# Ordering of the MLA rotary step between token tiles on the vector engine

A Trainium2 kernel in raw Bass, reviewed for correctness before it was run.

## The reference

~~~python
import math
import jax, jax.numpy as jnp
from jax import lax
import numpy as np
D_MODEL = 1024
BATCH = 1
SEQ = 512
DEPTH = 1
CHUNK = 64
EPS = 1e-6
NEG = -1e30
SWA_HEADS = 8
SWA_KV_HEADS = 2
SWA_HEAD_DIM = 64
SWA_WINDOW = 128
SWA_WINDOW_CHUNKS = SWA_WINDOW // CHUNK
MLA_HEADS = 8
MLA_Q_RANK = 256
MLA_KV_RANK = 128
MLA_NOPE_DIM = 64
MLA_ROPE_DIM = 32
MLA_V_DIM = 64
MLA_Q_BLOCK = 128
ROPE_THETA = 10000.0
SWA_Q_COLS = SWA_HEADS * SWA_HEAD_DIM
SWA_KV_COLS = SWA_KV_HEADS * SWA_HEAD_DIM
IN_COLS = SWA_Q_COLS + 2 * SWA_KV_COLS + MLA_Q_RANK + MLA_KV_RANK + MLA_ROPE_DIM
D_MIX = SWA_HEADS * SWA_HEAD_DIM + MLA_HEADS * MLA_V_DIM
PEER_HEADS = 8
PEER_N_KEYS = 128
PEER_N_EXPERTS = PEER_N_KEYS * PEER_N_KEYS
PEER_KEY_DIM = 128
PEER_TOPK = 16
PEER_TOKEN_BLOCK = 128
kernel_name = "hybrid_swa_mla_peer_adaln_block"
def rms_norm(x, g):
    xf = x.astype(jnp.float32)
    y = xf * lax.rsqrt(jnp.mean(xf * xf, axis=-1, keepdims=True) + EPS)
    return (y * g.astype(jnp.float32)).astype(x.dtype)
def rope(x, positions):
    d = x.shape[-1]
    freqs = ROPE_THETA ** (-jnp.arange(0, d, 2, dtype=jnp.float32) / d)
    ang = positions.astype(jnp.float32)[..., None] * freqs
    cos = jnp.cos(ang)[:, :, None, :]
    sin = jnp.sin(ang)[:, :, None, :]
    xf = x.astype(jnp.float32)
    x1, x2 = xf[..., : d // 2], xf[..., d // 2:]
    return jnp.concatenate([x1 * cos - x2 * sin, x1 * sin + x2 * cos], axis=-1).astype(x.dtype)
def alibi_slopes(n_heads):
    return jnp.exp2(-8.0 * jnp.arange(1, n_heads + 1, dtype=jnp.float32) / n_heads)
def swa_mixer(q, k, v, positions, q_norm, k_norm, sinks):
    B, S = q.shape[0], q.shape[1]
    NC = S // CHUNK
    G = SWA_HEADS // SWA_KV_HEADS
    W = SWA_WINDOW_CHUNKS
    q = rms_norm(q, q_norm).astype(jnp.float32) * (SWA_HEAD_DIM ** -0.5)
    k = rms_norm(k, k_norm).astype(jnp.float32)
    qc = q.reshape(B, NC, CHUNK, SWA_KV_HEADS, G, SWA_HEAD_DIM)
    def band(t):
        tc = t.reshape((B, NC, CHUNK) + t.shape[2:])
        pad = [(0, 0), (W - 1, 0)] + [(0, 0)] * (tc.ndim - 2)
        tp = jnp.pad(tc, pad)
        return jnp.concatenate([tp[:, j:j + NC] for j in range(W)], axis=2)
    kb = band(k)
    vb = band(v.astype(jnp.float32))
    pb = band(positions)
    scores = jnp.einsum('bcqkgd,bcskd->bckgqs', qc, kb)
    pq = positions.reshape(B, NC, CHUNK)
    dist = jnp.abs(pq[..., :, None] - pb[..., None, :]).astype(jnp.float32)
    slopes = alibi_slopes(SWA_HEADS).reshape(SWA_KV_HEADS, G)
    scores = scores - slopes[None, None, :, :, None, None] * dist[:, :, None, None]
    key_chunk = jnp.arange(NC)[:, None] - (W - 1) + jnp.arange(W * CHUNK)[None, :] // CHUNK
    valid = key_chunk >= 0
    scores = jnp.where(valid[None, :, None, None, None, :], scores, NEG)
    sink = sinks.astype(jnp.float32).reshape(SWA_KV_HEADS, G)[None, None, :, :, None, None]
    m = jnp.maximum(jnp.max(scores, axis=-1, keepdims=True), sink)
    p = jnp.exp(scores - m)
    denom = jnp.sum(p, axis=-1, keepdims=True) + jnp.exp(sink - m)
    o = jnp.einsum('bckgqs,bcskd->bcqkgd', p / denom, vb)
    return o.reshape(B, S, SWA_HEADS * SWA_HEAD_DIM)
def mla_mixer(c_q, c_kv, k_rope, positions, q_a_norm, kv_a_norm, w_uq, w_ukv, q_norm, k_norm):
    B, S = c_q.shape[0], c_q.shape[1]
    H = MLA_HEADS
    q = (rms_norm(c_q, q_a_norm) @ w_uq).reshape(B, S, H, MLA_NOPE_DIM + MLA_ROPE_DIM)
    q = jnp.concatenate([q[..., :MLA_NOPE_DIM], rope(q[..., MLA_NOPE_DIM:], positions)], axis=-1)
    kv = (rms_norm(c_kv, kv_a_norm) @ w_ukv).reshape(B, S, H, MLA_NOPE_DIM + MLA_V_DIM)
    k_nope, v = kv[..., :MLA_NOPE_DIM], kv[..., MLA_NOPE_DIM:]
    kr = rope(k_rope[:, :, None, :], positions)
    k = jnp.concatenate([k_nope, jnp.broadcast_to(kr, (B, S, H, MLA_ROPE_DIM))], axis=-1)
    q = rms_norm(q, q_norm).astype(jnp.float32) * ((MLA_NOPE_DIM + MLA_ROPE_DIM) ** -0.5)
    k = rms_norm(k, k_norm).astype(jnp.float32)
    v = v.astype(jnp.float32)
    outs = []
    for i in range(S // MLA_Q_BLOCK):
        start, end = i * MLA_Q_BLOCK, (i + 1) * MLA_Q_BLOCK
        s = jnp.einsum('bqhd,bkhd->bhqk', q[:, start:end], k[:, :end])
        q_chunk = (start + jnp.arange(MLA_Q_BLOCK)) // CHUNK
        k_chunk = jnp.arange(end) // CHUNK
        s = jnp.where(k_chunk[None, :] <= q_chunk[:, None], s, NEG)
        p = jax.nn.softmax(s, axis=-1)
        outs.append(jnp.einsum('bhqk,bkhd->bqhd', p, v[:, :end]))
    return jnp.concatenate(outs, axis=1).reshape(B, S, H * MLA_V_DIM)
def peer_ffn(h, w_query, sub_keys, u_table, v_table):
    B, S, D = h.shape
    T = B * S
    K = PEER_TOPK
    xt = h.reshape(T, D)
    q = (xt @ w_query).reshape(T, PEER_HEADS, 2, PEER_KEY_DIM // 2).astype(jnp.float32)
    s = jnp.einsum('thpd,hpnd->thpn', q, sub_keys.astype(jnp.float32))
    s_top, i_top = lax.top_k(s, K)
    cand = (s_top[:, :, 0, :, None] + s_top[:, :, 1, None, :]).reshape(T, PEER_HEADS, K * K)
    best, bi = lax.top_k(cand, K)
    ia, ib = bi // K, bi % K
    e = (jnp.take_along_axis(i_top[:, :, 0], ia, axis=-1) * PEER_N_KEYS
         + jnp.take_along_axis(i_top[:, :, 1], ib, axis=-1))
    g = jax.nn.softmax(best, axis=-1).astype(h.dtype)
    def block_fn(args):
        xb, eb, gb = args
        a = jax.nn.gelu(jnp.einsum('tkd,td->tk', u_table[eb], xb), approximate=False)
        return jnp.einsum('tk,tkd->td', gb * a, v_table[eb])
    nb = T // PEER_TOKEN_BLOCK
    y = lax.map(block_fn, (xt.reshape(nb, PEER_TOKEN_BLOCK, D),
                           e.reshape(nb, PEER_TOKEN_BLOCK, PEER_HEADS * K),
                           g.reshape(nb, PEER_TOKEN_BLOCK, PEER_HEADS * K)))
    return y.reshape(B, S, D)
def hybrid_layer(x, c, positions, w_ada, b_ada, norm1_g, norm2_g, w_in,
                 swa_q_norm, swa_k_norm, swa_sinks, mla_q_a_norm, mla_kv_a_norm,
                 mla_w_uq, mla_w_ukv, mla_q_norm, mla_k_norm, w_out,
                 peer_w_query, peer_sub_keys, peer_u, peer_v):
    B, S, D = x.shape
    ada = c @ w_ada + b_ada
    shift1, scale1, gate1, shift2, scale2, gate2 = [t[:, None, :] for t in jnp.split(ada, 6, axis=-1)]
    h = rms_norm(x, norm1_g) * (1.0 + scale1) + shift1
    z = h @ w_in
    o0 = SWA_Q_COLS
    o1 = o0 + SWA_KV_COLS
    o2 = o1 + SWA_KV_COLS
    o3 = o2 + MLA_Q_RANK
    o4 = o3 + MLA_KV_RANK
    q_a = z[..., :o0].reshape(B, S, SWA_HEADS, SWA_HEAD_DIM)
    k_a = z[..., o0:o1].reshape(B, S, SWA_KV_HEADS, SWA_HEAD_DIM)
    v_a = z[..., o1:o2].reshape(B, S, SWA_KV_HEADS, SWA_HEAD_DIM)
    out_a = swa_mixer(q_a, k_a, v_a, positions, swa_q_norm, swa_k_norm, swa_sinks)
    out_b = mla_mixer(z[..., o2:o3], z[..., o3:o4], z[..., o4:], positions,
                      mla_q_a_norm, mla_kv_a_norm, mla_w_uq, mla_w_ukv, mla_q_norm, mla_k_norm)
    mix = jnp.concatenate([out_a, out_b], axis=-1).astype(x.dtype) @ w_out
    x = x + gate1 * mix
    h2 = rms_norm(x, norm2_g) * (1.0 + scale2) + shift2
    x = x + gate2 * peer_ffn(h2, peer_w_query, peer_sub_keys, peer_u, peer_v)
    return x
def setup_inputs(seed: int = 0) -> dict:
    key = jax.random.key(seed)
    ks = jax.random.split(key, 24)
    f32 = jnp.float32
    L = DEPTH
    def nrm(k, shape, scale):
        return jax.random.normal(k, shape, f32) * scale
    def gain(k, shape):
        return 1.0 + 0.05 * jax.random.normal(k, shape, f32)
    x = jax.random.normal(ks[0], (BATCH, SEQ, D_MODEL), f32)
    c = jax.random.normal(ks[1], (BATCH, D_MODEL), f32)
    positions = (jnp.arange(SEQ, dtype=jnp.int32)[None, :]
                 + jax.random.randint(ks[2], (BATCH, 1), 0, 1024, dtype=jnp.int32))
    return {
        'x': x,
        'c': c,
        'positions': positions,
        'w_ada': nrm(ks[3], (L, D_MODEL, 6 * D_MODEL), 0.5 * D_MODEL ** -0.5),
        'b_ada': nrm(ks[4], (L, 6 * D_MODEL), 0.02),
        'norm1_g': gain(ks[5], (L, D_MODEL)),
        'norm2_g': gain(ks[6], (L, D_MODEL)),
        'w_in': nrm(ks[7], (L, D_MODEL, IN_COLS), D_MODEL ** -0.5),
        'swa_q_norm': gain(ks[8], (L, SWA_HEAD_DIM)),
        'swa_k_norm': gain(ks[9], (L, SWA_HEAD_DIM)),
        'swa_sinks': nrm(ks[10], (L, SWA_HEADS), 1.0),
        'mla_q_a_norm': gain(ks[11], (L, MLA_Q_RANK)),
        'mla_kv_a_norm': gain(ks[12], (L, MLA_KV_RANK)),
        'mla_w_uq': nrm(ks[13], (L, MLA_Q_RANK, MLA_HEADS * (MLA_NOPE_DIM + MLA_ROPE_DIM)), MLA_Q_RANK ** -0.5),
        'mla_w_ukv': nrm(ks[14], (L, MLA_KV_RANK, MLA_HEADS * (MLA_NOPE_DIM + MLA_V_DIM)), MLA_KV_RANK ** -0.5),
        'mla_q_norm': gain(ks[15], (L, MLA_NOPE_DIM + MLA_ROPE_DIM)),
        'mla_k_norm': gain(ks[16], (L, MLA_NOPE_DIM + MLA_ROPE_DIM)),
        'w_out': nrm(ks[17], (L, D_MIX, D_MODEL), D_MIX ** -0.5),
        'peer_w_query': nrm(ks[18], (L, D_MODEL, PEER_HEADS * PEER_KEY_DIM), D_MODEL ** -0.5),
        'peer_sub_keys': nrm(ks[19], (L, PEER_HEADS, 2, PEER_N_KEYS, PEER_KEY_DIM // 2), (PEER_KEY_DIM // 2) ** -0.5),
        'peer_u': nrm(ks[20], (L, PEER_N_EXPERTS, D_MODEL), D_MODEL ** -0.5),
        'peer_v': nrm(ks[21], (L, PEER_N_EXPERTS, D_MODEL), PEER_HEADS ** -0.5),
    }
def reference(x, c, positions, w_ada, b_ada, norm1_g, norm2_g, w_in,
              swa_q_norm, swa_k_norm, swa_sinks, mla_q_a_norm, mla_kv_a_norm,
              mla_w_uq, mla_w_ukv, mla_q_norm, mla_k_norm, w_out,
              peer_w_query, peer_sub_keys, peer_u, peer_v):
    for l in range(DEPTH):
        x = hybrid_layer(x, c, positions, w_ada[l], b_ada[l], norm1_g[l], norm2_g[l], w_in[l],
                         swa_q_norm[l], swa_k_norm[l], swa_sinks[l], mla_q_a_norm[l], mla_kv_a_norm[l],
                         mla_w_uq[l], mla_w_ukv[l], mla_q_norm[l], mla_k_norm[l], w_out[l],
                         peer_w_query[l], peer_sub_keys[l], peer_u[l], peer_v[l])
    return x
_drawn_inputs = setup_inputs
def setup_inputs(seed=0):
    import zlib
    import numpy as np
    out = dict(_drawn_inputs(seed))
    spreads = {}
    factors = {'norm1_g': 4.591,
     'swa_q_norm': 6.842,
     'swa_k_norm': 7.026,
     'mla_q_a_norm': 8.0,
     'mla_kv_a_norm': 4.289,
     'mla_q_norm': 8.0,
     'mla_k_norm': 8.0,
     'norm2_g': 5.47}
    for name, (base, spread) in spreads.items():
        noise = np.random.default_rng([zlib.crc32(name.encode()), seed]).standard_normal(out[name].shape)
        drawn = base * np.exp(spread * noise) if base else spread * noise
        out[name] = __import__('jax').numpy.asarray(drawn.astype(out[name].dtype))
    for name, factor in factors.items():
        out[name] = (out[name] * factor).astype(out[name].dtype)
    return out
~~~

## The kernel before

This version failed with a data race:

~~~text
RaceCondition: Single-core race (core 0)
WRITE(ropet_95) without proper synchronization with prior op READ(ropet_95) which is DVE instruction #185, but this WRITE is only synchronized with DVE instructions through #184.
Prior Instruction I-14850 : DVE TensorTensor wait:S[dve_step]>=109 out=[dt.float32@m_late_65_set+80:[[3072, 128], [96, 16], [1, 16]]] in=[dt.float32@ropet_95_set+512:[[768, 128], [1, 256]], dt.float32@ropet_95_set:[[768, 128], [1, 256]]] op=AluOpType.add  update:S[m_roped]++1
Current Instruction I-14852 : DVE TensorTensor wait:S[m_built]>=4 out=[dt.float32@ropet_95_set:[[768, 128], [1, 256]]] in=[dt.float32@m_late_65_set+1600:[[3072, 128], [96, 16], [1, 16]], dt.float32@trig_83_set+96:[[128, 128], [0, 16], [1, 16]]] op=AluOpType.mult 
~~~

Parts that the change does not touch are left out, as marked.

~~~python
import concourse.bass as bass
from concourse import mybir
from concourse.alu_op_type import AluOpType as ALU
from contextlib import ExitStack
F32 = mybir.dt.float32
F32R = mybir.dt.float32r
I32 = mybir.dt.int32
U32 = mybir.dt.uint32
ACT = mybir.ActivationFunctionType
X = mybir.AxisListType.X
P = 128
D = 1024
T = 512
KD = D // P
TT = T // P
EPS = 1e-6
NEG = -1e30
SH, SKV, SD = 8, 2, 64
SG = SH // SKV
MH, NOPE, ROPE, VD = 8, 64, 32, 64
QK = NOPE + ROPE
QRANK, KVRANK = 256, 128
IN_COLS = SH * SD + 2 * SKV * SD + QRANK + KVRANK + ROPE
Z_K = SH * SD
Z_V = Z_K + SKV * SD
Z_CQ = Z_V + SKV * SD
Z_CKV = Z_CQ + QRANK
Z_KR = Z_CKV + KVRANK
ROPE_THETA = 10000.0
PH, NK, KTOP, PD = 8, 128, 16, 64
NT = NK
HB = 4
CH = 512
DOT_BANKS = (7, 0)
TORD = (3, 0, 1, 2)
ND = TT - 1
TD = ND * P
SLOTS = PH * KTOP
S0, SEARCH, BUILD, GP = 16, 18, P // (2 * HB), 8
NROWS = 5
MASKED = 1e33
PW = 260
PI2_A, PI2_B, PI2_C = 6.28125, 0.0019350051879882812, 3.019916050e-07
ROUND = 12582912.0
def slope(h):
    return 2.0 ** (-8.0 * (h + 1) / SH)
def build(nc, xT, c, positions, position_cols, w_ada, b_ada, norm1_g, norm2_g, w_in, swa_q_norm, swa_k_norm,
# ... lines 48 to 50 left out
    with ctx:
        def sem(name):
            return ctx.enter_context(nc.semaphore(name))
        BASE = 16512
        END = 229344
# ... lines 56 to 148 left out
        ps = ctx.enter_context(nc.psum_tensor("ps", [P, 8, 512], F32))
        ada_ps = ps[:, 7, 0:6 * KD]
        gates = nc.dram_tensor("gates", (NT, P, TD - P), F32).ap()
        gelus = nc.dram_tensor("gelus", (NT, P, TD), F32).ap()
        keys = nc.dram_tensor("keys", (TT, P, 2 * PH * NK), F32).ap()
# ... lines 154 to 184 left out
        m_built = sem("m_built")
        m_roped = sem("m_roped")
        m_sq = sem("m_sq")
        m_var = sem("m_var")
# ... lines 189 to 276 left out
        NSMALL = 12
        units = [("s", b, kv, j) for b in range(TT) for kv in range(SKV) for j in (0, 2)] + \
                [("m", b, h, 0) for b in range(TT) for h in range(MH)]
        NU = len(units)
# ... lines 281 to 303 left out
        FILL, PER_BUILD = 4, 2
# ... lines 305 to 315 left out
        NGROUPS = ND * 2 * BUILD
# ... lines 317 to 428 left out
        def _(act):
# ... lines 430 to 502 left out
            def square_heads(tt):
                act.wait_ge(m_roped, tt + 1)
                nc.scalar.activation(msq, heads(tt), ACT.Square).then_inc(m_sq, 1)
            def root_heads(tt):
# ... lines 507 to 913 left out
                product(ps[:, h % 4, :], ("query", 1), (h % 4) * P, lambda k: h2hi[:, :, k, :], lambda k: h2lo[:, :, k, :]).then_inc(qp_ps, 1)
                if h == 6:
                    modulation(11)
            pe.wait_ge(qp_ps, PH)
            pe.sem_inc(chunk_used[slot[place["query", 1]][0]], 1)
            pe.wait_ge(sk_in, 16)
            def key_scores(tt):
                for h in range(PH):
                    if tt == 0:
                        pe.wait_ge(qp_sb, h + 1)
                    for half in range(2):
                        rows_ = slice(PD * half, PD * (half + 1))
                        last = nc.tensor.matmul(ps[:, 4 * (1 - tt % 2) + 2 * half + h // 4, (h % 4) * P:(h % 4 + 1) * P],
                                                qpT[rows_, h, TORD[tt] * P:(TORD[tt] + 1) * P], skT[rows_, h, :], start=True, stop=True)
                last.then_inc(key_ps, 1)
            for tt in range(TT):
                if tt == 0:
                    pe.wait_ge(ada_read, 1)
                if tt >= 2:
                    pe.wait_ge(s_copied, tt - 1)
                key_scores(tt)
            pe.wait_ge(h2_split, KD)
            pe.wait_ge(s_copied, TT - 1)
            pe.wait_ge(identr_ready, 1)
            for k in range(KD):
                out = x_tok[:, k * P:(k + 1) * P]
                nc.tensor.matmul(out, h2hi[:, TT - 1, k, :], identr[:], start=True, stop=False)
                last = nc.tensor.matmul(out, h2lo[:, TT - 1, k, :], identr[:], start=False, stop=True)
            last.then_inc(x_tok_ready, 1)
            def dot(n):
                pe.wait_ge(u_lo, n + 1)
                pe.wait_ge(gelu_done, n + 1)
                out = ps[:, DOT_BANKS[n % 2], 0:TD]
                for k in range(KD):
                    cols = slice(k * P, (k + 1) * P)
                    nc.tensor.matmul(out, hi[n % 3][:, cols], h2hi[:, 0:ND, k, :], start=(k == 0), stop=False)
                    nc.tensor.matmul(out, hi[n % 3][:, cols], h2lo[:, 0:ND, k, :], start=False, stop=False)
                    last = nc.tensor.matmul(out, lo[n % 3][:, cols], h2hi[:, 0:ND, k, :], start=False, stop=(k == KD - 1))
                last.then_inc(a_ps, 1)
            def token_gates(p, i, half):
                q = group(p, i, half)
                pe.wait_ge(oh_ready, q + 1)
                pe.wait_ge(ohw_ready, q + 1)
                pe.wait_ge(g_sb, q + 1)
                for t in range(HB):
                    last = nc.tensor.matmul(ps[:, 2 + half, t * P:(t + 1) * P], ohJ[half][:, t, :], ohW[half][:, t, :],
                                            start=True, stop=True)
                last.then_inc(oh_used, 1)
            def turn_slots(p):
                pe.wait_ge(ijw_ready, p)
                for f in range(3):
                    last = nc.tensor.transpose(ps[:, 6, f * P:(f + 1) * P], IJW[:, f, :, :], ident[:])
                last.then_inc(ijw_ps, 1)
            for n in range(NT):
                if n in building:
                    p, i = building[n]
                    if i == 0:
                        turn_slots(p)
                    dot(n)
                    for half in range(2):
                        token_gates(p, i, half)
                else:
                    dot(n)
            def mix(n):
                m = NT + n
                pe.wait_ge(v_lo, n + 1)
                pe.wait_ge(c_lo, n + 1)
                if n == 0:
                    pe.wait_ge(g_sb, NGROUPS + 2)
                for d in (1, 2, 3, 6, 7, 4, 5, 0) if n == 0 else range(KD):
                    if n == 0 and d == 7:
                        pe.wait_ge(gelu_done, NT + 1)
                    if n == 0 and d == 4:
                        pe.wait_ge(row_used, SLOTS)
                    if n == 0 and d == 0:
                        pe.wait_ge(gelu_done, NT + 2)
                    cols = slice(d * P, (d + 1) * P)
                    out = ps[:, d, 0:TD]
                    nc.tensor.matmul(out, hi[m % 3][:, cols], chi[n % 4][:], start=(n == 0), stop=False)
                    nc.tensor.matmul(out, hi[m % 3][:, cols], clo[n % 4][:], start=False, stop=False)
                    last = nc.tensor.matmul(out, lo[m % 3][:, cols], chi[n % 4][:], start=False, stop=False)
                last.then_inc(y_ps, 1)
            for n in range(NT - 3):
                mix(n)
            pe.wait_ge(v_lo, NT)
            pe.wait_ge(c_lo, NT)
            for d in range(KD):
                cols = slice(d * P, (d + 1) * P)
                out = ps[:, d, 0:TD]
                for n in range(NT - 3, NT):
                    m = NT + n
                    nc.tensor.matmul(out, hi[m % 3][:, cols], chi[n % 4][:], start=False, stop=False)
                    nc.tensor.matmul(out, hi[m % 3][:, cols], clo[n % 4][:], start=False, stop=False)
                    nc.tensor.matmul(out, lo[m % 3][:, cols], chi[n % 4][:], start=False, stop=(n == NT - 1))
                pe.wait_ge(row_used, 2 * SLOTS)
                nc.tensor.transpose(ps[:, d, TD:T], y_tok[:, cols], ident[:]).then_inc(y_ps, 1)
        @block.vector
        def _(dve):
            steps = [0]
            def settled(ins):
                steps[0] += 1
                ins.then_inc(dve_step, 1)
                dve.wait_ge(dve_step, steps[0])
            tt_ = nc.vector.tensor_tensor
            def reverse(rstd, sd):
                dve.wait_ge(sd, 1)
                settled(nc.vector.reciprocal(rstd, rstd))
            def modulate(j):
                n = place["ada", j]
                order = prepared.index(j)
                at, before = slot[n]
                dve.wait_ge(chunk_in[at], 16 * (before + 1))
                if order >= 2:
                    dve.wait_ge(ada_done, ada_order.index(prepared[order - 2]) + 1)
                sums = acc(j)
                settled(nc.vector.tensor_scalar(sums, chunk(n)[:, 0, :], cT[:, 0:1], None, ALU.mult))
                for k in range(1, KD):
                    settled(nc.vector.scalar_tensor_tensor(out=sums, in0=chunk(n)[:, k, :], scalar=cT[:, k:k + 1],
                                                           in1=sums, op0=ALU.mult, op1=ALU.add))
                dve.sem_inc(chunk_used[at], 1)
                dve.sem_inc(acc_done, 1)
            def modulation(piece, chunks_done):
                dve.wait_ge(ada_done, chunks_done)
                cols = slice(piece * KD, (piece + 1) * KD)
                settled(tt_(ada[:, cols], ada_ps[:, cols], b_cols[:, cols], ALU.add))
            dve.wait_ge(c_in, 16)
            modulate(prepared[0])
            reverse(rstd1, sd1)
            for j in prepared[1:3]:
                modulate(j)
            dve.wait_ge(small_in, 16 * NSMALL)
            modulation(1, 4)
            settled(nc.vector.scalar_tensor_tensor(out=gs[:], in0=ada[:, KD:2 * KD], scalar=1.0, in1=g1[:],
                                                   op0=ALU.add, op1=ALU.mult))
            modulation(0, 4)
            for k in range(KD):
                nc.vector.scalar_tensor_tensor(out=hT[:, k, :], in0=res[:, k, :], scalar=gs[:, k:k + 1], in1=rstd1,
                                               op0=ALU.mult, op1=ALU.mult).then_inc(h_scaled, 1)
            for f in range(ROPE // 2):
                last = nc.vector.memset(freq[:, f:f + 1], ROPE_THETA ** (-2.0 * f / ROPE))
            settled(last)
            tt_(g_mla[:, 0, :], g_mla[:, 0, :], g_mla[:, 1, :], ALU.mult)
            settled(tt_(g_swa[:, 0, :], g_swa[:, 0, :], g_swa[:, SH, :], ALU.mult))
            nc.vector.tensor_scalar(g_mla[:, 0, :], g_mla[:, 0, :], QK ** -0.5, None, ALU.mult)
            settled(nc.vector.tensor_scalar(g_swa[:, 0, :], g_swa[:, 0, :], SD ** -0.5, None, ALU.mult))
            nc.vector.tensor_copy(g_swa[:, 1:SKV, :], g_swa[:, 0, :].unsqueeze(1).to_broadcast([P, SKV - 1, SD]))
            nc.vector.tensor_copy(posk, posk_i)
            settled(nc.vector.tensor_copy(posqf[:], posq[:]))
            for sc in range(2):
                settled(tt_(ang[:, :, sc, :], posqf[:].unsqueeze(2).to_broadcast([P, TT, ROPE // 2]),
                            freq[:].unsqueeze(1).to_broadcast([P, TT, ROPE // 2]), ALU.mult))
                nc.vector.tensor_scalar(turns[:, :, sc, :], ang[:, :, sc, :], 0.15915494309189535,
                                        0.25 if sc == 0 else 0.0, ALU.mult, ALU.add)
            settled(nc.vector.memset(sm[:], 0.0))
            settled(nc.vector.tensor_scalar(turns, turns, ROUND, None, ALU.add))
            settled(nc.vector.tensor_scalar(turns, turns, ROUND, None, ALU.subtract))
            for part in (PI2_A, PI2_B, PI2_C):
                settled(nc.vector.scalar_tensor_tensor(out=ang.rearrange("p t s f -> p (t s f)"),
                                                       in0=turns.rearrange("p t s f -> p (t s f)"), scalar=-part,
                                                       in1=ang.rearrange("p t s f -> p (t s f)"), op0=ALU.mult, op1=ALU.add))
            settled(nc.vector.tensor_scalar(ang[:, :, 0, :], ang[:, :, 0, :], 1.5707963267948966, None, ALU.add))
            nc.vector.tensor_scalar(ang, ang, 3.1415925, -3.1415925, ALU.min, ALU.max).then_inc(ang_ready, 1)
            for b in range(TT):
                k0 = 0 if b else P
                settled(nc.vector.tensor_scalar(distm[:, b, k0:256], posk[:, (b - 1) * P + k0:(b + 1) * P],
                                                posqf[:, b:b + 1], None, ALU.subtract))
                settled(nc.vector.scalar_tensor_tensor(out=distm[:, b, k0:256], in0=distm[:, b, k0:256], scalar=-1.0,
                                                       in1=distm[:, b, k0:256], op0=ALU.mult, op1=ALU.max))
                if b:
                    nc.vector.memset(distm[0:64, b, 0:64], MASKED)
                    nc.vector.memset(distm[64:128, b, 0:128], MASKED)
                settled(nc.vector.memset(distm[0:64, b, 192:256], MASKED))
            for j in prepared[3:7]:
                modulate(j)
            for tt in range(TT):
                dve.wait_ge(z_stat, tt + 1)
                nc.vector.tensor_reduce(ss[:, tt, SH:10], zsq_k[:, tt, :].rearrange("p (h d) -> p h d", d=SD), X, ALU.add)
            dve.wait_ge(z_stat, 2 * TT)
            nc.vector.tensor_scalar(rz[:, :, 10:11], ss[:, :, 10:11], 1.0 / QRANK, EPS, ALU.mult, ALU.add)
            settled(nc.vector.tensor_scalar(rz[:, :, 11:12], ss[:, :, 11:12], 1.0 / KVRANK, EPS, ALU.mult, ALU.add))
            nc.vector.tensor_scalar(rz[:, :, SH:10], ss[:, :, SH:10], 1.0 / SD, EPS, ALU.mult, ALU.add).then_inc(z_var, 1)
            dve.wait_ge(z_sd, 1)
            settled(nc.vector.reciprocal(rz[:, :, SH:12], rz[:, :, SH:12]))
            for tt in range(TT):
                zh = z[:, tt, Z_K:Z_V].rearrange("p (h d) -> p h d", d=SD)
                zc, zk = z[:, tt, Z_CQ:Z_CKV], z[:, tt, Z_CKV:Z_KR]
                settled(tt_(zh, zh, rz[:, tt, SH:10].unsqueeze(2).to_broadcast([P, SKV, SD]), ALU.mult))
                tt_(zh, zh, g_swa[:, 0:SKV, :], ALU.mult)
                nc.vector.scalar_tensor_tensor(out=zc, in0=zc, scalar=rz[:, tt, 10:11], in1=g_cq[:],
                                               op0=ALU.mult, op1=ALU.mult)
                nc.vector.scalar_tensor_tensor(out=zk, in0=zk, scalar=rz[:, tt, 11:12], in1=g_ckv[:],
                                               op0=ALU.mult, op1=ALU.mult).then_inc(zn_ready, 1)
            def sum_queries(tt):
                dve.wait_ge(zq_stat, tt + 1)
                nc.vector.tensor_reduce(ss[:, tt, 0:SH], zsq_q.rearrange("p (h d) -> p h d", d=SD), X, ALU.add).then_inc(zq_summed, 1)
                dve.wait_ge(zq_summed, tt + 1)
                nc.vector.tensor_scalar(rz[:, tt, 0:SH], ss[:, tt, 0:SH], 1.0 / SD, EPS, ALU.mult, ALU.add).then_inc(z_var, 1)
            dve.wait_ge(trig_ready, 1)
            def rope(tt):
                dve.wait_ge(m_built, tt + 1)
                m = heads(tt)
                x1, x2 = m[:, :, NOPE:NOPE + 16], m[:, :, NOPE + 16:QK]
                cos = trig[:, tt, 0, :].unsqueeze(1).to_broadcast([P, 2 * MH, 16])
                sin = trig[:, tt, 1, :].unsqueeze(1).to_broadcast([P, 2 * MH, 16])
                t0, t1, t2 = (ropet[:, i, :, :] for i in range(3))
                tt_(t0, x1, cos, ALU.mult)
                tt_(t1, x2, sin, ALU.mult)
                settled(tt_(t2, x1, sin, ALU.mult))
                settled(tt_(x1, t0, t1, ALU.subtract))
                settled(tt_(t0, x2, cos, ALU.mult))
                tt_(x2, t2, t0, ALU.add).then_inc(m_roped, 1)
            def sum_heads(tt):
                dve.wait_ge(m_sq, tt + 1)
                settled(nc.vector.tensor_reduce(mss[:], msq, X, ALU.add))
                nc.vector.tensor_scalar(mrz[:], mss[:], 1.0 / QK, EPS, ALU.mult, ALU.add).then_inc(m_var, 1)
            def norm_heads(tt):
                dve.wait_ge(m_sd, tt + 1)
                m = heads(tt)
                settled(nc.vector.reciprocal(mrz[:], mrz[:]))
                settled(tt_(m, m, mrz[:].unsqueeze(2).to_broadcast([P, 2 * MH, QK]), ALU.mult))
                tt_(m[:, 0:MH, :], m[:, 0:MH, :], g_mla[:, 0, :].unsqueeze(1).to_broadcast([P, MH, QK]), ALU.mult).then_inc(m_ready, 1)
            def norm_queries(tt):
                dve.wait_ge(z_sd, 2 + tt)
                settled(nc.vector.reciprocal(rz[:, tt, 0:SH], rz[:, tt, 0:SH]))
                zh = z[:, tt, 0:Z_K].rearrange("p (h d) -> p h d", d=SD)
                tt_(zh, zh, rz[:, tt, 0:SH].unsqueeze(2).to_broadcast([P, SH, SD]), ALU.mult).then_inc(zqn_ready, 1)
            sum_queries(0)
            norm_queries(0)
            rope(0)
            sum_heads(0)
            sum_queries(1)
            norm_heads(0)
            norm_queries(1)
            rope(1)
            sum_heads(1)
            sum_queries(2)
            norm_heads(1)
            norm_queries(2)
            rope(2)
            rope(3)
            sum_heads(2)
            norm_heads(2)
            sum_queries(3)
            sum_heads(3)
            norm_queries(3)
            norm_heads(3)
            def bias_and_max(u):
                kind, b, sub, j0 = units[u]
                dve.wait_ge(s_done, u + 1)
                if u >= 4:
                    dve.wait_ge(pt_ps, u - 3)
                nk = len(key_tiles(kind, b)) * P
                if kind == "s":
                    k0 = 256 - nk
                    for j in range(2):
                        nc.vector.scalar_tensor_tensor(out=pb[:, u % 4, j, k0:256], in0=distm[:, b, k0:256],
                                                       scalar=-slope(sub * SG + j0 + j), in1=ps[:, u % 3, j * 256 + k0:j * 256 + 256],
                                                       op0=ALU.mult, op1=ALU.add)
                    h0 = sub * SG + j0
                    settled(nc.vector.tensor_copy(pb[:, u % 4, :, 256:257], sinks[:, h0:h0 + 2].unsqueeze(2)))
                    nc.vector.tensor_reduce(nm[:, u % 4, :], pb[:, u % 4, :, k0:257], X, ALU.max, negate=True).then_inc(biased, 1)
                else:
                    settled(nc.vector.memset(ps[0:64, u % 3, b * P + 64:(b + 1) * P], NEG))
                    nc.vector.tensor_reduce(nm[:, u % 4, 0:1], ps[:, u % 3, 0:nk], X, ALU.max, negate=True).then_inc(biased, 1)
            def scale_probs(u):
                kind, b, _, _ = units[u]
                dve.wait_ge(exp_done, u + 1)
                nj = heads_of(kind)
                nk = len(key_tiles(kind, b)) * P
                settled(nc.vector.reciprocal(rsm[:, u % 4, 0:nj], sm[:, u % 4, 0:nj]))
                for j in range(nj):
                    v = pb[:, u % 4, j, 256 - nk:256] if kind == "s" else p_view(u, kind)[:, 0, 0:nk]
                    last = nc.vector.tensor_scalar(v, v, rsm[:, u % 4, j:j + 1], None, ALU.mult)
                last.then_inc(p_ready, 1)
            def copy_out(u):
                kind, b, sub, j0 = units[u]
                dve.wait_ge(o_ps, u + 1)
                cols = slice(b * P, (b + 1) * P)
                if kind == "s":
                    ins = nc.vector.tensor_copy(oT[:, 2 * sub + j0 // 2, cols], ps[:, 3 * (u % 2) + 3, 0:P])
                else:
                    rows = slice(64 * (sub % 2), 64 * (sub % 2) + 64)
                    ins = nc.vector.tensor_copy(oT[rows, 4 + sub // 2, cols], ps[rows, 3 * (u % 2) + 3, 0:P])
                ins.then_inc(o_sb, 1)
            for piece in (2, 4):
                modulation(piece, 8)
            settled(nc.vector.scalar_tensor_tensor(out=gs[:], in0=ada[:, 4 * KD:5 * KD], scalar=1.0, in1=g2[:],
                                                   op0=ALU.add, op1=ALU.mult))
            bias_and_max(0)
            for u in range(NU):
                if u + 1 < NU:
                    bias_and_max(u + 1)
                scale_probs(u)
                if u >= 2:
                    copy_out(u - 2)
            copy_out(NU - 2)
            copy_out(NU - 1)
            def low_w(key, count):
                dve.wait_ge(w_hi, count)
                whi, wlo = parts[key]
                tt_(wlo[:], chunk(place[key]), whi[:].bitcast(F32), ALU.subtract).then_inc(w_split, 1)
            for k in range(KD):
                dve.wait_ge(o_hi, k + 1)
                tt_(oTlo[:, k, :], oT[:, k, :], oThi[:, k, :].bitcast(F32), ALU.subtract).then_inc(o_split, 1)
            low_w(("out", 0), 1)
            low_w(("out", 1), 2)
            modulate(6)
            for m in range(KD):
                dve.wait_ge(mix_ps, m + 1)
                nc.vector.scalar_tensor_tensor(out=res[:, m, :], in0=ps[:, m % 4, :], scalar=ada[:, 2 * KD + m:2 * KD + m + 1],
                                               in1=res[:, m, :], op0=ALU.mult, op1=ALU.add).then_inc(x1_ready, 1)
                if m == 4:
                    modulate(7)
                if m == 5:
                    low_w(("query", 0), 3)
            modulation(3, 10)
            reverse(rstd2[:], sd2)
            def low_h2(k):
                dve.wait_ge(h2_hi, k + 1)
                nc.vector.scalar_tensor_tensor(out=h2lo[:, :, k, :], in0=h2T[:, k, :].rearrange("p (t c) -> p t c", t=TT),
                                               scalar=ada[:, 3 * KD + k:3 * KD + k + 1],
                                               in1=h2hi[:, :, k, :].bitcast(F32), op0=ALU.add, op1=ALU.subtract).then_inc(h2_split, 1)
            for k in range(KD):
                nc.vector.scalar_tensor_tensor(out=h2T[:, k, :], in0=res[:, k, :], scalar=gs[:, k:k + 1], in1=rstd2[:],
                                               op0=ALU.mult, op1=ALU.mult).then_inc(h2_scaled, 1)
                if k:
                    low_h2(k - 1)
            low_h2(KD - 1)
            low_w(("query", 1), 4)
            modulate(10)
            modulate(11)
            modulation(5, 12)
            dve.sem_inc(ada_read, 1)
            def top16(vals, idx, lists, n, between):
                for a in range(n):
                    last = nc.vector.max(vals(a)[:, 0:8], lists(a))
                settled(last)
                for a in range(n):
                    last = nc.vector.max_index(idx(a)[:, 0:8], vals(a)[:, 0:8], lists(a))
                settled(last)
                between()
                for a in range(n):
                    last = nc.vector.match_replace(lists(a), vals(a)[:, 0:8], lists(a), -3.0e38)
                settled(last)
                for a in range(n):
                    last = nc.vector.max(vals(a)[:, 8:16], lists(a))
                settled(last)
                between()
                for a in range(n):
                    last = nc.vector.max_index(idx(a)[:, 8:16], vals(a)[:, 8:16], lists(a))
                settled(last)
            def row_dot(g):
                dve.wait_ge(row_in[g % NROWS], 16 * (g // NROWS + 1))
                row = rows[g % NROWS]
                nc.vector.scalar_tensor_tensor(out=row, in0=row, scalar=1.0, in1=x_tok, op0=ALU.mult, op1=ALU.mult,
                                               accum_out=aa[:, g:g + 1]).then_inc(row_used, 1)
            def search(p, between):
                if p == 0:
                    dve.wait_ge(s_copied, 1)
                else:
                    dve.wait_ge(s_in, p * 16)
                top16(lambda a: sv[:, a % PH, a // PH, :], lambda a: six[:, a % PH, a // PH, :], lambda a: s[:, a, :], 2 * PH, between)
                dve.sem_inc(s_free, 1)
                if p == 0:
                    dve.wait_ge(key_ps, TT)
                    dve.wait_ge(s_out[0], 16)
                    dve.wait_ge(s_out[1], 32)
                nc.vector.tensor_copy(sixf[:], six[:])
                settled(tt_(cand[:], sv[:, :, 0, :].unsqueeze(3).to_broadcast([P, PH, KTOP, KTOP]),
                           sv[:, :, 1, :].unsqueeze(2).to_broadcast([P, PH, KTOP, KTOP]), ALU.add))
                top16(lambda a: best[:, a, :], lambda a: bi[:, a, :],
                      lambda a: cand[:, a, :, :].rearrange("p i j -> p (i j)"), PH, between)
                tt_(eW[:], best[:], best[:, :, 0:1].to_broadcast([P, PH, KTOP]), ALU.subtract).then_inc(best_ready, 1)
                nc.vector.tensor_scalar(bia[:, 0, :, :], bi[:], 4, None, ALU.logical_shift_right)
                settled(nc.vector.tensor_scalar(bia[:, 1, :, :], bi[:], 15, None, ALU.bitwise_and))
                settled(nc.vector.tensor_copy(abf[:], bia[:]))
                for half in range(2):
                    settled(tt_(eq, abf[:, half, :, :].unsqueeze(3).to_broadcast([P, PH, KTOP, KTOP]),
                               iota[:, 0:KTOP].unsqueeze(1).unsqueeze(1).to_broadcast([P, PH, KTOP, KTOP]), ALU.is_equal))
                    settled(tt_(eq, eq, sixf[:, :, half, :].unsqueeze(2).to_broadcast([P, PH, KTOP, KTOP]), ALU.mult))
                    settled(nc.vector.tensor_reduce(IJW[:, half, :, :], eq, X, ALU.add))
                dve.wait_ge(best_exp, p + 1)
                settled(nc.vector.tensor_reduce(eS[:], eW[:], X, ALU.add))
                settled(nc.vector.reciprocal(eR[:], eS[:]))
                out = wg[:].rearrange("p (h k) -> p h k", h=PH) if p == 0 else IJW[:, 2, :, :]
                return tt_(out, eW[:], eR[:].unsqueeze(2).to_broadcast([P, PH, KTOP]), ALU.mult)
            def one_hot(p, i, half):
                q, col = group(p, i, half), (2 * i + half) * HB
                dve.wait_ge(oh_used, q + 1)
                each = iota[:].unsqueeze(1).to_broadcast([P, HB, P])
                tt_(eqI[:, half, :, :], each, ps[:, 6, col:col + HB].unsqueeze(2).to_broadcast([P, HB, P]), ALU.is_equal)\
                    .then_inc(eq_ready, 1)
                tt_(ohJ[half][:], each, ps[:, 6, P + col:P + col + HB].unsqueeze(2).to_broadcast([P, HB, P]), ALU.is_equal)\
                    .then_inc(oh_ready, 1)
            settled(search(0, lambda: None))
            settled(nc.vector.scalar_tensor_tensor(out=Ef[:].rearrange("p (h k) -> p h k", h=PH), in0=IJW[:, 0, :, :], scalar=float(NK),
                                                   in1=IJW[:, 1, :, :], op0=ALU.mult, op1=ALU.add))
            nc.vector.tensor_copy(E[:], Ef[:]).then_inc(e_ready, 1)
            settled(nc.vector.memset(aa[:], 0.0))
            g = 0
            def fill():
# ... lines 1315 to 1382 left out
def kernel(**inputs):
# ... lines 1384 to 1409 left out
    args = {n: nc.dram_tensor(f"in_{n}", v.shape, mybir.dt.from_np(v.dtype), kind="ExternalInput").ap()
            for n, v in sent.items()}
    args["outT"] = nc.dram_tensor("out_T", (KD, P, T), F32, kind="ExternalOutput").ap()
# ... lines 1413 to 1416 left out
~~~

## The change

The vector engine applies the rotary embedding to the MLA query and key heads, one token tile at a time, through one three-slot scratch buffer. Two tiles now run back to back, so each tile after the first waits until the previous tile's rotary step has completed before the scratch is written again. The wait reuses `m_roped`, the semaphore that the last add of each tile already raises for the scalar engine, so no further increment or settling step is needed.

~~~diff
--- before.py
+++ after.py
@@ -1110,8 +1110,10 @@
                 nc.vector.tensor_scalar(rz[:, tt, 0:SH], ss[:, tt, 0:SH], 1.0 / SD, EPS, ALU.mult, ALU.add).then_inc(z_var, 1)
             dve.wait_ge(trig_ready, 1)
             def rope(tt):
                 dve.wait_ge(m_built, tt + 1)
+                if tt:
+                    dve.wait_ge(m_roped, tt)
                 m = heads(tt)
                 x1, x2 = m[:, :, NOPE:NOPE + 16], m[:, :, NOPE + 16:QK]
                 cos = trig[:, tt, 0, :].unsqueeze(1).to_broadcast([P, 2 * MH, 16])
                 sin = trig[:, tt, 1, :].unsqueeze(1).to_broadcast([P, 2 * MH, 16])
~~~

## The check

The check is the build for the chip, then a run in the instruction-level simulator with its race detector on. The run must end, and the outputs must be finite and agree with the reference within bounds. The ways it can end:

A. it passes
B. a data race: two accesses to the same memory (SBUF, PSUM or DRAM) that nothing orders, a PSUM bank conflict among them
C. a semaphore race: a wait that different increments can meet, or an increment or clear that is not ordered with a wait and can change what the wait sees
D. deadlock or hang: instructions wait on each other for ever, whether the build finds the cycle, the simulator stops, or the run times out
E. NaN or inf turns up in an output or on the way
F. wrong values: finite, but they differ from the reference by more than the check allows
G. a read of memory that was never written or still holds another tile's data, or an access out of bounds
H. the build refuses the kernel: no space, an operand or instruction that the hardware rules do not allow, or a check of the builder such as low-precision accumulation
I. the chip stops the program with an error

## The review, before the run

**The reported hazard.** The scratch `ropet` holds 768 floats per partition: t0 at 0, t1 at 256, t2 at 512. The last instruction of `rope(2)`, `tt_(x2, t2, t0, ALU.add).then_inc(m_roped, 1)`, reads t2 and t0 and is not settled. The first instruction of `rope(3)` writes t0. The calls `rope(2)` and `rope(3)` are adjacent, so no `settled` lies between them. The skill page "VectorE: DVE Perf Modes" says that VectorE program order alone does not make a dependent access safe, so a wait is required.

**Does the new wait close it?** `dve.wait_ge(m_roped, tt)` in `rope(3)` asks for 3. The adds of tiles 0, 1 and 2 give 1, 2 and 3, so the third increment is exactly the prior instruction #185. The report counts synchronisation cumulatively ("through #184"), so the wait covers #185 and everything before it. The wait precedes the writes of t0, t1 and t2.

**Counts and deadlock.** `rope(0)` skips the wait. Tiles 1, 2 and 3 wait for 1, 2 and 3, each raised by an instruction earlier in the same queue. No other engine has to move, so the new wait cannot block. In the shown code only `rope` raises `m_roped`, always on DVE and in order, so no other increment can meet the wait.

**Inside one trip.**
- t0 and t1 are unsettled, but the settled t2 write follows them and covers both.
- The x1 write is settled before t0 is written again.
- The second t0 write is settled before the final add reads t0 and overwrites x2.

**Head buffers.** `m_late` is 3072 wide, two slots of 16 × 96 = 1536. `rope(2)` writes x2 at 80 and `rope(3)` reads x1 at 1600 = 1536 + 64. The slots are disjoint. The `trig` offset 96 = 3 × 32 is tile 3's cosine.

**ACT side of tile 2.** `square_heads(2)` waits for `m_roped` 3, `sum_heads(2)` waits for `m_sq` 3, and `norm_heads(2)` waits for `m_sd` 3. The unsettled x2 write is therefore ordered through ACT before the in-place normalisation.

**`msq`, the place that deserves the least trust.** In `square_heads` it is a single buffer with no tile index, and that function waits only on `m_roped`. With `rope(3)` ahead of `sum_heads(2)`, `m_roped` 4 no longer implies that `sum_heads(2)` has read `msq`. `square_heads(3)` is safe only if ACT runs `root_heads(2)` first. By its role that step waits for `m_var` 3, which follows the settled reduction of `msq`. The ACT order is in omitted lines. The shown DVE order (sum 2, norm 2, then sum 3) fits root before square, but does not prove it.

**`mss` and `mrz`.** `sum_heads(3)` rewrites both after `norm_heads(2)`, which has waited for `m_sd` 3 and settled its last read of `mrz`. This is safe.

**Queries of tile 3.** `sum_queries(3)` waits for `zq_stat` 4, its reduction is waited on through `zq_summed` 4, and `norm_queries(3)` waits for `z_sd` 5. The values match. A cycle would arise if ACT ran `root_heads(3)` before squaring tile 3's queries, because `sum_heads(3)` stands after `sum_queries(3)` on DVE. That order is also hidden.

**Reuse of the scratch bytes.** Any buffer laid over `ropet` must still wait for `rope(3)`. That allocation is not shown, and this change only adds ordering.

**Numerics, shapes, build.** No operand, shape, dtype or PSUM bank changes. Two waits in a row are already used elsewhere, for instance three in `search` for p = 0. The arithmetic is unchanged, so NaN, wrong values and build refusals are unlikely from this edit.

The reported race is closed by count. What remains is exposure to faults further along the reordered tail, which the failed run had not reached.

Chances: A 0.74, B 0.12, C 0.02, D 0.05, E 0.01, F 0.03, G 0.01, H 0.01, I 0.01.

Forecast: A

## The result

The version passed the check. It also gave the right result on a Trainium2 chip.

## Why

The failed run of the version before supplies the comparison. Its report names a read and a write of `ropet_95`. The read is the add with output at `m_late_65_set+80` and inputs at offsets 512 and 0 of the scratch, that is `tt_(x2, t2, t0, ALU.add).then_inc(m_roped, 1)`. The write is a multiply that waits for `S[m_built]>=4`, which is `dve.wait_ge(m_built, tt + 1)` with tt = 3. So the pair is the last instruction of `rope(2)` and the first of `rope(3)`, `tt_(t0, x1, cos, ALU.mult)`.

**The scratch.** The only change adds `dve.wait_ge(m_roped, tt)` for tt above 0. In `rope(3)` it asks for 3. The adds of tiles 0, 1 and 2 raise `m_roped` by one each, so the third increment belongs to the very instruction that the report called #185. The wait stands before the writes of t0, t1 and t2, so it orders all three slots, not t0 alone.

**Why the earlier tiles were not reported.** After `rope(0)` and `rope(1)` comes `sum_heads`. In the code shown, its `dve.wait_ge(m_sq, tt + 1)` is met only after the scalar engine has passed `act.wait_ge(m_roped, tt + 1)` for the same tile. The add is therefore finished before the next `rope` starts. The calls `rope(2)` and `rope(3)` are adjacent, so this path is missing there. For tiles 1 and 2 the new wait repeats an order that already held.

**No deadlock from the wait.** In code order the holder, the add of tile tt - 1, comes first on the vector queue. The waiter, the start of tile tt, comes after it. The add needs nothing from the later tile.

**Inside a trip.** The second write of t0 follows `settled(tt_(x1, t0, t1, ALU.subtract))`, and the final add follows a settled write of t0. This part is unchanged.

**The reordered tail.** `msq` has no tile index, and the one wait inside `square_heads(3)` is for `m_roped` 4, which, with `rope(3)` ahead of `sum_heads(2)` in both versions, can come before `sum_heads(2)` has read `msq`. The scalar engine must be held until that read is done, for instance by running the root step of tile 2 first. The lines that fix this order are left out. The passing run reported no race and did not hang, so the order holds in that run, but the line that makes it hold cannot be quoted. The same is true of the query squares of tile 3 against `root_heads(3)`.

**Small slips, not run.** With `dve.wait_ge(m_roped, tt - 1)`, `rope(3)` would ask for 2, which the add of tile 1 already meets, and the reported pair would stay open. With `tt + 1`, the waiter at the start of `rope(1)` would stand before its holder, the add at the end of the same `rope(1)`, on one queue. The queue would stop there. A wait placed after the first multiply would come too late for t0.

The evidence does not settle whether the earlier version would have given wrong numbers on a chip. That version failed in the race detector, and no chip run of it is given.

## On a chip

A simulator pass leaves open how far the vector engine's instructions overlap in real time; for this version there is one right result on a Trainium2 chip, which does not measure that overlap. The skill page "VectorE: DVE Perf Modes" reports stale data on trn2 for a read after an unwaited write on the same engine. It gives no measurement for the write after a read at issue here, so the chip behaviour of the version without the wait rests on nothing shown.

## The review in hindsight

The forecast was right. The deciding step was "so the third increment is exactly the prior instruction #185": it tied the wait value 3 in `rope(3)` to the instruction in the report, and the review then noted that the wait precedes the writes of all three scratch slots. The check that each increment is "raised by an instruction earlier in the same queue" closed the deadlock question for the new wait.

The review rightly put its least trust in `msq`, since with `rope(3)` ahead of `sum_heads(2)` the value `m_roped` 4 does not protect it. It left that point open because the scalar engine's order is in omitted lines, and the run showed no fault there.

One flaw is real but small. The review cites the skill page for any "dependent access", while the page measured reads after writes. The hazard here is a write after a read, and the tool's report alone was enough to show that a wait was required.

## What to carry to other kernels

When two calls that share a scratch buffer are moved next to each other, look for the wait that used to sit between them, since it may have been the only order between the last read and the next write. If the gap is to be closed with a semaphore that the last reader already raises, count its increments up to that reader, check that the wait value equals that count and that the wait stands before the first write, and check that no other increment can meet the wait and that earlier readers of the buffer are ordered too. Then check every single-copy buffer further down the chain, because an early step may have lost an order that the old call sequence gave for free.
